# A change to a kernel

A Trainium2 kernel in raw Bass. Each change is traced through the code before it is run; then its result is given, and at the end why.

## The inputs

From the reference program:

~~~python
D_MODEL = 1024
BATCH = 1
SEQ = 512
DEPTH = 1
N_META = 16
M_HEADS = 4
M_HEAD_DIM = D_MODEL // 8
M_WIDTH = M_HEADS * M_HEAD_DIM
M_CHUNK = 64
CONV_WIDTH = 4
A_HEADS = 8
A_HEAD_DIM = D_MODEL // 16
A_WIDTH = A_HEADS * A_HEAD_DIM
KV_RANK = D_MODEL // 8
IDX_HEADS = 4
IDX_DIM = 64
IDX_SCALE = (IDX_HEADS * IDX_DIM) ** -0.5
TOPK_MAX = 256
Q_BLOCK = 128
REL_BUCKETS = 32
REL_MAX_EXACT = 16
REL_MAX_DIST = 128
N_EXPERTS = 16
N_GROUPS = 4
TOPK_EXPERTS = 2
D_EXPERT = D_MODEL // 2
DN_ALPHA = (2 * DEPTH) ** 0.25
DN_BETA = (8 * DEPTH) ** -0.25
IN_SPLITS = (M_WIDTH, M_WIDTH, M_WIDTH, M_WIDTH, M_HEADS, M_HEADS,
             A_WIDTH, KV_RANK, IDX_HEADS * IDX_DIM, IDX_DIM, IDX_HEADS,
             D_MODEL, D_MODEL)
N_IN = sum(IN_SPLITS)
kernel_name = 'hybrid_mlstm_dsa_moe_deepnorm'
_drawn_inputs = setup_inputs
def setup_inputs(seed: int = 0) -> dict:
    key = jax.random.key(seed)
    ks = jax.random.split(key, 26)
    nrm = lambda k, shape, s: jax.random.normal(k, shape, jnp.float32) * s
    gain = lambda k, shape: 1.0 + nrm(k, shape, 0.02)
    L, D, E = DEPTH, D_MODEL, N_EXPERTS
    b_if = jnp.concatenate([nrm(ks[5], (L, M_HEADS), 0.1),
                            jnp.linspace(3.0, 6.0, M_HEADS)[None] + nrm(ks[6], (L, M_HEADS), 0.1)], axis=-1)
    return {
        'x': nrm(ks[0], (BATCH, SEQ, D), 1.0),
        'meta_tokens': nrm(ks[1], (N_META, D), 1.0),
        'ln_in_g': gain(ks[2], (D,)),
        'ln_in_b': nrm(ks[3], (D,), 0.02),
        'w_in': nrm(ks[4], (L, D, N_IN), D ** -0.5),
        'conv_w': nrm(ks[7], (L, CONV_WIDTH, 2 * M_WIDTH), CONV_WIDTH ** -0.5),
        'b_if': b_if,
        'mnorm_g': gain(ks[8], (L, M_WIDTH)),
        'kv_norm_g': gain(ks[9], (L, KV_RANK)),
        'w_uk': nrm(ks[10], (L, A_HEADS, KV_RANK, A_HEAD_DIM), KV_RANK ** -0.5),
        'w_uv': nrm(ks[11], (L, A_HEADS, KV_RANK, A_HEAD_DIM), KV_RANK ** -0.5),
        'w_branch_m': nrm(ks[12], (L, M_WIDTH, D), M_WIDTH ** -0.5),
        'w_branch_a': nrm(ks[13], (L, A_WIDTH, D), A_WIDTH ** -0.5),
        'w_out': nrm(ks[14], (L, D, D), D ** -0.5 * DN_BETA),
        'ln1_g': gain(ks[15], (L, D)),
        'ln1_b': nrm(ks[16], (L, D), 0.02),
        'w_router': nrm(ks[17], (D, E), D ** -0.5),
        'b_router': nrm(ks[18], (E,), 0.01),
        'w_gate': nrm(ks[19], (L, E, D, D_EXPERT), D ** -0.5),
        'w_up': nrm(ks[20], (L, E, D, D_EXPERT), D ** -0.5),
        'w_down': nrm(ks[21], (L, E, D_EXPERT, D), D_EXPERT ** -0.5 * DN_BETA),
        'ln2_g': gain(ks[22], (L, D)),
        'ln2_b': nrm(ks[23], (L, D), 0.02),
        'rel_bias': nrm(ks[24], (REL_BUCKETS, A_HEADS), 0.2),
    }
def setup_inputs(seed=0):
    import zlib
    import numpy as np
    out = dict(_drawn_inputs(seed))
    spreads = {}
    factors = {'mnorm_g': 4.464, 'kv_norm_g': 4.53, 'ln2_g': 2.823, 'ln2_b': 2.909}
    for name, (base, spread) in spreads.items():
        noise = np.random.default_rng([zlib.crc32(name.encode()), seed]).standard_normal(out[name].shape)
        drawn = base * np.exp(spread * noise) if base else spread * noise
        out[name] = jnp.asarray(drawn.astype(out[name].dtype))
    for name, factor in factors.items():
        out[name] = (out[name] * factor).astype(out[name].dtype)
    return out
~~~

## The kernel

This version passes the check below. Parts that the changes do not touch are left out, as marked.

~~~python
import math
from contextlib import ExitStack
import numpy as np
import concourse.bass as bass
from concourse import mybir
F32 = mybir.dt.float32
F32R = mybir.dt.float32r
F16 = mybir.dt.float16
BF16 = mybir.dt.bfloat16
I32 = mybir.dt.int32
U32 = mybir.dt.uint32
ALU = mybir.AluOpType
ACT = mybir.ActivationFunctionType
AX = mybir.AxisListType
P = 128
D = 1024
KC = D // P
S = 512
TT = S // P
META = 16
T = META + S
MH = 4
MW = MH * P
CONV = 4
AH, AD = 8, 64
R = 128
# ... lines 27 to 46 left out
STRIP = T
HALF = T // 2
# ... lines 49 to 64 left out
def build(nc, a, onehot, router_const, entries, no_token, slot_numbers, out, h_dram, table_dram, h1_dram, list_dram, y_dram):
    w_in = a["w_in"][0].rearrange("(c p) n -> p c n", p=P)
    with ExitStack() as ctx:
        base = 16640
        def at(name, shape, dtype, kb):
            return nc.alloc_sbuf_tensor_at(name, shape, dtype, offset=base + int(kb * 1024))
        def sem(name):
            return ctx.enter_context(nc.semaphore(name))
# ... lines 73 to 76 left out
        def little(name, shape, dtype=F32):
            nonlocal small_at
            n = int(np.prod(shape[1:])) * (2 if dtype in (BF16, F16) else 4)
            t = at(name, shape, dtype, small_at)
            small_at += -(-n // 32) * 32 / 1024
            assert small_at <= 62, small_at
            return t
        ident = little("ident", [P, P])
# ... lines 85 to 105 left out
        rsum = little("rsum", [P, AH])
# ... lines 107 to 111 left out
        hscl = little("hscl", [P, TT * MH])
        total2 = little("total2", [P, TT])
        negmu2 = little("negmu2", [P, TT])
        spread2 = little("spread2", [P, TT])
        var2 = little("var2", [P, TT])
        relb = little("relb", [BUCKETS, AH])
        tri_rank = little("tri_rank", [P, P], BF16)
        ones_b = little("ones_b", [P, P], BF16)
        mv1 = little("mv1", [P, TT, 2])
        rstd1 = little("rstd1", [P, TT])
        brout = little("brout", [P, NE])
        rconst = little("rconst", [P, 2 * NE + GROUPS])
# ... lines 124 to 133 left out
        A0 = 62.0
        hT_hi = at("hT_hi", [P, KC, T], F32R, A0)
        hT_lo = at("hT_lo", [P, KC, T], F32R, A0 + 16.5)
        kT = at("kT", [P, MH, T], F32, A0 + 34)
# ... lines 138 to 152 stand in the diff
        cacc = at("cacc", [P, 2, T], F32, A0 + 106.25)
        dw = at("dw", [P, 2, (TT * (TT + 1) // 2) * P + S], F32, A0 + 94)
        md = at("md", [P, S], F32, A0 + 108)
        qidxT = at("qidxT", [P, IH // 2, S], F32, A0 + 110.5)
        kidx2 = at("kidx2", [P, T], F32, A0 + 114.5)
        score = at("score", [P, S], F32, A0 + 116.5625)
        smallT = at("smallT", [P, T], F32, A0 + 118.625)
        c_tok = at("c_tok", [P, TT + 1, R], F32, A0 + 120.75)
        cT = at("cT", [P, T], F32, A0 + 123.25)
# ... lines 162 to 176 stand in the diff
        gates = [at(f"gate{i}", [P, S], F32, A0 + (69.5 + 2 * i if i < 12 else 108 + 2 * (i - 12))) for i in range(2 * KC)]
        hm_hi = at("hm_hi", [P, MH, S], F32R, A0 + 34)
        hm_lo = at("hm_lo", [P, MH, S], F32R, A0 + 42)
# ... lines 180 to 215 left out
        low = [ctx.enter_context(nc.psum_tensor(f"low{i}", [P, 1024], F32)) for i in range(2)]
        bank = [low[0][:, 0:512], low[0][:, 512:1024], low[1][:, 0:512], low[1][:, 512:1024]]
        wide = [ctx.enter_context(nc.psum_tensor(f"wide{i}", [P, 1024], F32)) for i in range(2)]
        bank += [wide[0][:, 0:512], wide[0][:, 512:1024], wide[1][:, 0:512], wide[1][:, 512:1024]]
        names = """
            const_done vec_step act_step pool_step zero_done
            table_in wuk_loaded table_done table_out strips_loaded
            load_consts load_late
            var_ready rstd_ready xn_ready xt_done hi_x lo_x affine_m xm_ready shift_ready h_ready h_stored
            hi_ready lo_ready
            block_done block_out kv_done kv_out
# ... lines 227 to 236 stand in the diff
            late_consts z_added var1_ready rstd1_ready h1t_done h1t_used h1t_out h1_ready h1_stored gained
            router_done scores_ready chosen_ready  dest_ready  listed lists_loaded lists_ready
            m_hi_ready m_lo_ready m_used xe_done xe_hi_ready xe_lo_ready gate_ready hid_ready hd_done
# ... lines 240 to 256 left out
        U_GATE = len(units)
        GATE_ORDER = [6, 7, 0, 1, 2, 3, 4, 5]
# ... lines 259 to 261 left out
        for half in range(2):
            for name in ("w_branch_m", "w_branch_a"):
                w = a[name][0].rearrange("(k p) n -> p k n", p=P)
                units.append([(w[:, :, half * 512:half * 512 + 512], 0, 512)])
        U_OUT = len(units)
        w_out = a["w_out"][0].rearrange("(k p) n -> p k n", p=P)
        for half in range(2):
            for kh in range(2):
                units.append([(w_out[:, kh * 4:kh * 4 + 4, half * 512:half * 512 + 512], 0, 512)])
# ... lines 271 to 283 stand in the diff
            if u == 0:
                return q["kv_done"], 1
            if u < U_GATE:
                return q["block_done"], B_QI + 2 * u
            if u < U_BR:
                return q["block_done"], gate_block(u - U_GATE) + 2
# ... lines 290 to 292 left out
        def expert_unit(e, part):
            if part < 4:
                w = a["w_gate" if part < 2 else "w_up"][0]
                half = w[bass.ds(e, 1), (part % 2) * (D // 2):(part % 2 + 1) * (D // 2), :]
                return half.rearrange("o (k p) n -> p (o k) n", p=P)
            half = a["w_down"][0][bass.ds(e, 1), :, (part % 2) * (D // 2):(part % 2 + 1) * (D // 2)]
# ... lines 299 to 301 left out
        def both_halves(t):
            return t.rearrange("p (x y) -> p x y", x=2)[:, :, 0:HALF]
        def in_halves(t):
            return t.rearrange("p (x y) -> p x y", x=2)
        def logits_at(m):
            qb = m // AH
            if qb < TT - 1:
                return bank[4 + m % 4][:, 0:META + P * (qb + 1)]
            return wide[m % 2][:, 512 - META:512 + S]
        block = ctx.enter_context(nc.Block())
        @block.sync
        def _(sp):
# ... lines 314 to 341 left out
            for u in range(RAW + 1, U_GATE):
                load(u)
                if u == 4:
# ... lines 345 to 350 stand in the diff
            for stored in table_stored:
                sp.wait_ge(stored, 16 * AH // 2)
            for h in range(AH):
# ... lines 354 to 360 stand in the diff
                    sp.wait_ge(q["heads_lo"], 2 * MH)
                    for i in range(TT):
                        sp.dma_start(h1[:, i, :], h_dram[i * P:(i + 1) * P, :]).then_inc(q["h_loaded"], 16)
# ... lines 364 to 414 left out
        def _(pool):
            step = Chain(pool, q["pool_step"])
            nc.gpsimd.memset(raw[:, 0, :], 0.0).then_inc(q["zero_done"], 1)
            pool.wait_ge(q["zero_done"], 1)
            step(nc.gpsimd.memset(mhalf[:, :], -0.5))
            step(nc.gpsimd.memset(css[:, :], 1.0))
            step(nc.gpsimd.memset(ones_b[:, :], 1.0))
            step(nc.gpsimd.memset(tri_rank[:, :], 1.0))
            step(nc.gpsimd.affine_select(out=tri_rank[:, :], in_=tri_rank[:, :], compare_op=ALU.is_ge, fill=0.0,
                                         base=-1, pattern=[[1, P]], channel_multiplier=-1))
            step(nc.gpsimd.memset(ident[:, :], 0.0))
            step(nc.gpsimd.affine_select(out=ident[:, :], in_=ident[:, :], compare_op=ALU.not_equal, fill=1.0,
                                         base=0, pattern=[[-1, P]], channel_multiplier=1))
            nc.gpsimd.tensor_copy(ident_b[:, :], ident[:, :]).then_inc(q["const_done"], 1)
# ... lines 429 to 437 left out
            step(nc.gpsimd.affine_select(out=tri_qs[:, :], in_=tri_qs[:, :], compare_op=ALU.is_ge, fill=NOT_CAUSAL,
                                         base=0, pattern=[[-1, P]], channel_multiplier=1))
            step(nc.gpsimd.memset(tri_st[:, :], 0.0))
            step(nc.gpsimd.affine_select(out=tri_st[:, :], in_=tri_st[:, :], compare_op=ALU.is_ge, fill=NEG_MASK,
                                         base=0, pattern=[[1, P]], channel_multiplier=-1))
            step(nc.gpsimd.memset(mask[:, 0:P], 0.0))
            step(nc.gpsimd.affine_select(out=mask[:, 0:P], in_=mask[:, 0:P], compare_op=ALU.is_ge, fill=NEG_MASK,
                                         base=0, pattern=[[-1, P]], channel_multiplier=1))
# ... lines 446 to 459 left out
            for stored in table_stored:
                pool.wait_ge(stored, 16 * AH // 2)
# ... lines 462 to 542 left out
        def _(act):
            step = Chain(act, q["act_step"])
            def split_hi(u):
# ... lines 546 to 548 left out
                nc.scalar.activation(w_hi[:, u % SPL, :], raw[:, u % RAW, :], ACT.Copy).then_inc(q["hi_ready"], 1)
            def tables_out(h0):
                for h in (h0, h0 + 1):
# ... lines 552 to 554 left out
                    nc.scalar.activation(ftab[:, h % 4, :], wide[h % 2][:, 0:FX], ACT.Copy).then_inc(q["table_out"], 1)
# ... lines 556 to 560 left out
            for i in range(TT):
                act.wait_ge(q["shift_ready"], i + 1)
                nc.scalar.activation(xn[:, i, :], xn[:, i, :], ACT.Identity, bias=shift0[:, i:i + 1], scale=rstd[:, i:i + 1]).then_inc(q["xn_ready"], 1)
            split_hi(0)
            act.wait_ge(q["load_consts"], 16 * 2)
            for c in range(KC):
                act.wait_ge(q["xt_done"], c + 1)
                if c % 2:
                    nc.scalar.activation(hT_hi[:, c, META:T], bank[4 + c % 4][:, :], ACT.Identity,
                                         bias=lnb[:, c:c + 1], scale=lng[:, c:c + 1]).then_inc(q["hi_x"], 1)
# ... lines 571 to 575 left out
                nc.scalar.activation(hT_hi[:, c, META:T], tmpT[:, c % 2, :], ACT.Copy).then_inc(q["hi_x"], 1)
            act.wait_ge(q["affine_m"], 1)
            nc.scalar.activation(hT_hi[:, :, 0:META], tmpM[:, :, :], ACT.Copy).then_inc(q["hi_x"], 1)
            split_hi(1)
            tables_store(0)
            act.wait_ge(q["block_done"], B_SMALL + 1)
            step(nc.scalar.activation(kidx2[0:64, :].rearrange("p (x y) -> p x y", x=2), both_halves(low[0][0:64, :]), ACT.Copy))
            step(nc.scalar.activation(kidx2[64:128, :].rearrange("p (x y) -> p x y", x=2), both_halves(low[0][0:64, :]), ACT.Copy))
            nc.scalar.activation(smallT[64:128, :].rearrange("p (x y) -> p x y", x=2), both_halves(low[0][64:128, :]), ACT.Copy).then_inc(q["block_out"], 1)
            act.wait_ge(q["block_out"], 1)
            act.wait_ge(q["kv_done"], 1)
            nc.scalar.activation(in_halves(cT[:, :]), both_halves(low[1][:, :]), ACT.Copy).then_inc(q["kv_out"], 1)
# ... lines 588 to 604 left out
            def evac(b, dst, func=ACT.Copy):
                act.wait_ge(q["block_done"], b + 1)
                src = bank[b % 2][:, :]
                if len(dst.shape) == 3:
                    src = bank[b % 2][:, 0:dst.shape[1] * dst.shape[2]].rearrange("p (x y) -> p x y", x=dst.shape[1])
                elif len(dst.shape) == 4:
                    src = src.rearrange("p (x y z) -> p x y z", x=dst.shape[1], y=dst.shape[2])
                nc.scalar.activation(dst, src, func).then_inc(q["block_out"], 1)
# ... lines 613 to 627 left out
            def conv_in(i):
                b = B_KM + i
                if i >= 2:
                    act.wait_ge(q["conv_done"], i - 1)
                else:
                    act.wait_ge(q["const_done"], 3)
                act.wait_ge(q["block_done"], b + 1)
                nc.scalar.activation(in_halves(pre[:, i % 2, CONV - 1:]), both_halves(wide[i % 2][:, :]), ACT.Copy).then_inc(q["block_out"], 1)
            def silu(i):
                act.wait_ge(q["conv_done"], i + 1)
                dst = (kT if i < MH else qT)[:, i % MH, :]
                nc.scalar.activation(dst, cacc[:, i % 2, :], ACT.Silu).then_inc(q["silu_done"], 1)
            evac(B_QA, qaT[:, 0, :])
            evac(B_QA + 1, qaT[:, 1, :])
            index_relu(0)
            split_hi(4)
            evac(B_QA + 2, qaT[:, 2, :])
            evac(B_QA + 3, qaT[:, 3, :])
            index_relu(1)
            split_hi(5)
# ... lines 648 to 670 stand in the diff
            act.wait_ge(q["const_done"], 3)
            for n in range(2):
                for t2 in range(2):
                    evac(B_V + 2 * n + t2, v_ext[:, 2 * t2:2 * t2 + 2, 2 * n:2 * n + 2, 0:P])
# ... lines 675 to 678 left out
            nc.scalar.activation(v_ext[0:META, TT, :, 0:P], bank[3][0:META, :].rearrange("p (x y) -> p x y", x=MH), ACT.Copy).then_inc(q["vm_ready"], 1)
            act.wait_ge(q["m_ready"], 1)
            nc.scalar.activation(rows[64:68, 0, :], rows[64:68, 0, :], ACT.Exp, scale=-1.0).then_inc(q["em_ready"], 1)
            for i in range(MH):
# ... lines 683 to 691 stand in the diff
                    if h == 0:
                        act.wait_ge(q["ut_ready"], 1)
                    if h >= 2:
                        act.wait_ge(q["block_done"], B_NUM + 2 * (h - 1))
# ... lines 696 to 702 left out
                if h == 0:
                    evac(B_EARLY, gates[2 * GATE_ORDER[0] + 1][:, :], ACT.Sigmoid)
                if h:
                    for t2 in range(2):
                        b = B_NUM + 2 * (h - 1) + t2
                        evac(b, num[:, 2 * t2:2 * t2 + 2, h - 1, :])
            def gate_out(n):
# ... lines 710 to 716 stand in the diff
                for i in range(4):
                    h = 4 * (n % 2) + i
                    act.wait_ge(q["l_ready"], 4 * n + i + 1)
                    nc.scalar.activation(prob[:, h, 0:w], prob[:, h, 0:w], ACT.Exp, scale=-1.0, bias=nmax[:, h:h + 1],
                                         accum_out=psums[:, h:h + 1]).then_inc(q["e_ready"], 1)
            exps(0)
            for n in range(2 * TT):
# ... lines 724 to 730 stand in the diff
                    exps(n + 1)
                if n < 2:
                    split_hi(U_GATE + n + 2)
            for i in range(MH):
                act.wait_ge(q["hm_ready"], MH)
                nc.scalar.activation(hm_hi[:, i, :], oT[:, i, :], ACT.Copy).then_inc(q["heads_hi"], 1)
            for i in range(MH):
                act.wait_ge(q["ha_ready"], 2 * TT)
                nc.scalar.activation(ha_hi[:, i, :], h_aT[:, i, :], ACT.Copy).then_inc(q["heads_hi"], 1)
# ... lines 740 to 742 left out
            for half in range(2):
                for i in range(4):
                    c = 4 * half + i
                    act.wait_ge(q["y_ready"], c + 1)
                    nc.scalar.activation(yT_hi[:, c, :], yf[:, c % 2, :], ACT.Copy).then_inc(q["y_hi"], 1)
# ... lines 748 to 752 left out
            def m_split_hi(n, j=0):
# ... lines 754 to 760 left out
                nc.scalar.activation(m_hi[n % MS][:, :], (m_spare if is_last(n, j) else m_raw[slot])[:, :], ACT.Copy).then_inc(q["m_hi_ready"], 1)
# ... lines 762 to 764 left out
            def turned_out(i):
# ... lines 766 to 768 left out
                nc.scalar.activation(h1T[:, i % 2, :], wide[i % 2][:, :], ACT.Copy).then_inc(q["h1t_out"], 1)
# ... lines 770 to 781 left out
            nc.scalar.activation(tmp_r[0][:, :, :], bank[0][:, 0:TT * NE].rearrange("p (i x) -> p i x", i=TT), ACT.Sigmoid).then_inc(q["scores_ready"], 1)
            m_split_hi(MS - 1)
            def xe_hi_out(e):
                act.wait_ge(q["xe_done"], e + 1)
                nc.scalar.activation(xe_hi[:, :, :], wide[1][:, :].rearrange("p (c x) -> p c x", c=KC), ACT.Copy).then_inc(q["xe_hi_ready"], 1)
# ... lines 787 to 789 left out
            def hd_hi_out(e):
                act.wait_ge(q["hd_done"], e + 1)
                nc.scalar.activation(hd_hi[:, :, :], bank[3][:, :].rearrange("p (c x) -> p c x", c=F // P), ACT.Copy).then_inc(q["hd_hi_ready"], 1)
            def result_out(slot, used, stored):
                act.wait_ge(q["m_used"], used)
                act.wait_ge(q["ye_free"], stored)
                nc.scalar.activation(ye[slot][:, :], wide[0][:, :], ACT.Copy).then_inc(q["y_out"], 1)
# ... lines 797 to 823 left out
            for half in range(2):
                act.wait_ge(q["m_used"], MU * NE - 1 + half)
                nc.scalar.activation(ye[1][:, half * 512:half * 512 + 512], bank[4 + half][:, :], ACT.Copy).then_inc(q["y_out"], 1)
# ... lines 827 to 849 left out
        def _(pe):
            def take(b):
                pe.wait_ge(q["block_out"], max(b - 1, 1))
                return bank[b % 2]
# ... lines 854 to 862 left out
            def by_channel(outp, u, m, lo, hi):
                wh, wl = has(u)
                for k in range(KC):
                    mm = product(outp, (wh[:, k, m:m + P], wl[:, k, m:m + P]),
                                 (hT_hi[:, k, lo:hi], hT_lo[:, k, lo:hi]), k == 0, k == KC - 1)
                return mm
            def all_tokens(pair, u, m):
                wh, wl = has(u)
                for k in range(KC):
                    for half in range(2):
                        lo = half * HALF
# ... lines 874 to 910 left out
            all_tokens(low[0], 0, 0).then_inc(q["block_done"], 1)
            all_tokens(low[1], 0, R).then_inc(q["kv_done"], 1)
            def channel_unit(u, b):
                for m in range(2):
                    by_channel(take(b + m)[:, :], u, m * P, META, T).then_inc(q["block_done"], 1)
            def conv_unit(u, c):
                for m in range(2):
                    if c == 0 and m == 0:
                        pe.wait_ge(q["relu_ready"], 2 * IH)
                    pe.wait_ge(q["block_out"], B_KM + c + m - 1)
                    all_tokens(wide[(c + m) % 2], u, m * P).then_inc(q["block_done"], 1)
            def index_scores(n):
                if n:
                    pe.wait_ge(q["relu_ready"], 4 * n)
                for i in range(IH):
                    lo = (i % 2) * 64
# ... lines 927 to 930 left out
            by_channel(take(B_QI)[:, :], 1, 0, META, T).then_inc(q["block_done"], 1)
# ... lines 932 to 936 left out
            by_channel(take(B_QI + 1)[:, :], 1, P, META, T).then_inc(q["block_done"], 1)
# ... lines 938 to 943 left out
            channel_unit(2, B_QA)
            pe.wait_ge(q["table_out"], AH)
            pe.wait_ge(q["block_out"], B_QI + 2)
            index_scores(0)
            channel_unit(3, B_QA + 2)
            index_scores(1)
            pe.wait_ge(q["widx_ready"], 1)
            for i in range(TT):
# ... lines 952 to 966 stand in the diff
                    o = take(B_V + 2 * n + t2)
                    for t in range(2):
                        lo = META + (2 * t2 + t) * P
                        mm = by_token(o[:, t * 256:(t + 1) * 256], 8 + n, 0, 256, lo, lo + P)
                    mm.then_inc(q["block_done"], 1)
                    if n == 0 and t2 == 1:
                        pe.wait_ge(q["block_out"], B_V)
                        index_scores(2)
            channel_unit(10, B_O)
            channel_unit(11, B_O + 2)
            pe.wait_ge(q["em_ready"], 1)
            for i in range(TT + 1):
                n, lo = (P, META + (i - 1) * P) if i else (META, 0)
                nc.tensor.transpose(bank[2][0:n, 320 + 4 * i:324 + 4 * i], rows[64:68, 1, lo:lo + n], ident[64:68, 64:68])
# ... lines 981 to 990 stand in the diff
                if h < MH:
                    if h:
                        pe.wait_ge(q["d_ready"], h)
                        pe.wait_ge(q["w_ready"], h)
                    nc.tensor.matmul(bank[3][:, :], sel_row[64:68, h, :], rows[64:68, 2, META:T], start=True, stop=True).then_inc(q["negm_done"], 1)
                    nc.tensor.matmul(bank[4][0:META, :], kT[:, h, 0:META], qT[:, h, META:T], start=True, stop=True)
                    for j in range(TT):
                        o = bank[5][:, :] if j == 0 else bank[6][:, 0:384] if j == 1 else bank[7][:, 0:256] if j == 2 else bank[7][:, 256:384]
                        mm = nc.tensor.matmul(o, kT[:, h, META + j * P:META + (j + 1) * P], qT[:, h, META + j * P:T], start=True, stop=True)
                    mm.then_inc(q["st_done"], 1)
                if h == 0:
                    by_channel(take(B_EARLY)[:, :], U_GATE, P, META, T).then_inc(q["block_done"], 1)
                if h:
                    g = h - 1
                    pe.wait_ge(q["w_ready"], h)
                    for i in range(TT):
                        if i % 2 == 0:
                            o = take(B_NUM + 2 * g + i // 2)
                        oo = o[:, (i % 2) * (P + 1):(i % 2 + 1) * (P + 1)]
                        nc.tensor.matmul(oo, dw[0:META, g % 2, DOFF[TT] + i * P:DOFF[TT] + (i + 1) * P], v_ext[0:META, TT, g, :], start=True, stop=False)
                        for j in range(i + 1):
                            lo = DOFF[j] + (i - j) * P
# ... lines 1013 to 1070 stand in the diff
                    mm.then_inc(q["block_done"], 1)
# ... lines 1072 to 1083 stand in the diff
            pe.wait_ge(q["block_out"], B_END)
            for half in range(2):
                for br in range(2):
                    u = U_BR + 2 * half + br
# ... lines 1088 to 1090 left out
                    for i in range(4):
                        if half and br == 0:
# ... lines 1093 to 1241 left out
        def _(dve):
# ... lines 1243 to 1308 left out
            def index_sum(n):
                qb, w = n + 1, P * (n + 2)
# ... lines 1311 to 1332 left out
            def conv(i):
                cb = (i + MH) % (2 * MH)
                dve.wait_ge(q["block_out"], B_KM + i + 1)
                if i >= 2:
                    dve.wait_ge(q["silu_done"], i - 1)
# ... lines 1338 to 1344 left out
                ins.then_inc(q["conv_done"], 1)
# ... lines 1346 to 1382 left out
            for h in range(MH):
# ... lines 1384 to 1391 left out
                scale = float(P ** -0.5)
# ... lines 1393 to 1396 left out
                v.scalar_tensor_tensor(out=wm, in0=bank[4][0:META, :], scalar=scale, in1=wm, op0=ALU.mult, op1=ALU.mult).then_inc(q["w_ready"], 1)
            dve.wait_ge(q["block_out"], B_NUM + 2 * MH)
# ... lines 1399 to 1411 left out
            dve.wait_ge(q["block_done"], B_NUM + 2 * MH)
# ... lines 1413 to 1422 left out
            def biased(n):
                qb = n // 2
                w = META + P * (qb + 1)
                for i in range(4):
                    h = 4 * (n % 2) + i
                    dve.wait_ge(q["logits_done"], 4 * n + i + 1)
                    if n >= 2 and i == 0:
                        dve.wait_ge(q["block_done"], B_PT + 4 * (n - 1))
                    v.tensor_tensor_reduce(out=prob[:, h, 0:w], in0=logits_at(4 * n + i)[:, 0:w],
                                           in1=strips[:, h, STRIP - w:STRIP], scale=-1.0, scalar=3.0e38, op0=ALU.add, op1=ALU.min,
# ... lines 1433 to 1449 stand in the diff
                if n + 1 < 2 * TT:
                    biased(n + 1)
                if n:
# ... lines 1453 to 1460 stand in the diff
            for i in range(MH):
                dve.wait_ge(q["heads_hi"], i + 1)
# ... lines 1463 to 1470 left out
            for half in range(2):
                for i in range(4):
# ... lines 1473 to 1476 left out
                    v.tensor_tensor(ytmp[:, i, :], bank[4 + i][:, :], gates[c][:, :], ALU.mult).then_inc(q["bm_ready"], 1)
# ... lines 1478 to 1497 left out
            def add_part(half, i, part_at):
                dve.wait_ge(q["z_part"], part_at)
                part = h1[:, i, half * 512:(half + 1) * 512]
                v.scalar_tensor_tensor(out=part, in0=part, scalar=ALPHA, in1=bank[i if half else 4 + i][:, :], op0=ALU.mult, op1=ALU.add).then_inc(q["z_added"], 1)
                dve.wait_ge(q["z_added"], 4 * half + i + 1)
# ... lines 1503 to 1525 left out
            pair = pairs[:, :, :]
# ... lines 1527 to 1565 left out
            def lists_out(e0, e1):
                n = e1 - e0
                dve.wait_ge(q["router_done"], 2 + e1)
                pair = bank[2][:, 2 * e0:2 * e1].rearrange("p (e x) -> p e x", x=2)
# ... lines 1570 to 1693 left out
~~~

## The check

Each version is built for the chip and then run in the instruction-level simulator with its race detector on. The run must end, and the outputs must be finite and agree with the reference within bounds. A version can fail by a data race, a semaphore race, a deadlock, NaN or inf, wrong values, a read of memory that it has not written, or a refusal by the build. The simulator fills memory that was never written with NaN and refuses most reads of bytes that still belong to an earlier tile.

## Change 1, to the kernel above

~~~diff
--- before.py
+++ after.py
@@ -138,15 +138,15 @@
         qT = at("qT", [P, MH, T], F32, A0 + 42.5)
         v_ext = at("v_ext", [P, TT + 1, MH, P + 1], F32, A0 + 51)
         oT = at("oT", [P, MH, S], F32, A0 + 61.5)
-        q_lat = at("q_lat", [P, AH, S], F32, A0 + 69.5)
+        khT = at("khT", [P, AH // 2, T], F32, A0 + 69.5)
         gbc = at("gbc", [P, D], F32, A0 + 69.5)
         bbc = at("bbc", [P, D], F32, A0 + 73.5)
         xm = at("xm", [META, D], F32, A0 + 77.5)
         tmpT = at("tmpT", [P, 2, S], F32, A0 + 81.5)
-        wuk = at("wuk", [P, AH, AD], F32, A0 + 81.5)
+        wuk = at("wuk", [P, AH, AD], F32, A0 + 136.5)
         kvg = at("kvg", [P, R], F32, A0 + 139)
-        qaT = at("qaT", [P, AH // 2, S], F32, A0 + 85.5)
-        num = at("num", [P, TT, MH, P + 1], F32, A0 + 85.5)
+        qaT = at("qaT", [P, AH // 2, S], F32, A0 + 77.75)
+        num = at("num", [P, TT, MH, P + 1], F32, A0 + 85.75)
         xn = at("xn", [P, TT, D], F32, A0 + 94)
         relu = at("relu", [P, IH, S], F32, A0 + 94)
         pre = at("pre", [P, 2, CONV - 1 + T], F32, A0 + 102)
@@ -162,15 +162,16 @@
         mask = at("mask", [P, (TT * (TT + 1) // 2) * P], BF16, A0 + 125.5)
         rows = at("rows", [P, 3, T], F32, A0 + 128)
         sel_row = at("sel_row", [P, MH, P], F32, A0 + 134.25)
-        wukT = at("wukT", [P, AH // 2, P], F32, A0 + 136.5)
         tmpM = at("tmpM", [P, KC, META], F32, A0 + 138.5)
         strips = at("strips", [P, AH, STRIP], F32, A0 + 34)
         hn = at("hn", [P, TT, MW], F32, A0 + 94)
         pT = at("pT", [P, TT, AH // 2, P], F32, A0 + 51)
-        pTm = at("pTm", [META, AH // 2, P], F32, A0 + 59)
-        prob = at("prob", [P, AH, STRIP], F32, A0 + 85.5)
-        o_lat = at("o_lat", [P, AH // 2, P], F32, A0 + 102.5)
-        wuv = at("wuv", [P, AH, AD], F32, A0 + 118.5)
+        pTm = at("pTm", [P, P], F32, A0 + 59)
+        prob = at("prob", [P, AH, STRIP], F32, A0 + 85.75)
+        wuv = at("wuv", [P, AH, AD], F32, A0 + 142.25)
+        v_h = at("v_h", [P, TT, AH * AD], F32, A0 + 128)
+        v_m = at("v_m", [P, 2, AD], F32, A0 + 136)
+        pm = at("pm", [P, 2, P], F32, A0 + 59.5)
         h_aT = at("h_aT", [P, AH // 2, S], F32, A0 + 136.5)
         ftab = at("ftab", [P, 4, FX], F32, A0 + 51)
         oneh = at("oneh", [BUCKETS, FX], F32, A0 + 139.5)
@@ -227,10 +228,10 @@
              fabs_ready ckv_done css_ready cvar_ready crs_ready c_ready ct_done ct_ready
             wt_done widx_ready idx_done relu_ready relu_used mask_ready
             m_ready em_ready ut_done ut_ready
-             silu_done conv_done wukt_done wukt_ready
+             silu_done conv_done kh_done kh_out vh_done vh_out
             negm_done st_done md_ready d_ready w_ready
             hvar_ready hrs_ready hn_ready hnt_done hm_ready
-            logits_done l_ready e_ready p_ready  ptm_done ptm_ready pv_done olat_ready uv_done ha_ready
+            logits_done l_ready e_ready p_ready  pm_ready ptm_done ptm_ready pv_done ha_ready
             heads_hi heads_lo
             bm_done ba_done bm_ready y_ready y_hi y_lo
             z_part h_loaded  vm_ready
@@ -271,13 +272,14 @@
         NU = len(units)
         def unit3(t, slot, u):
             return t[:, slot, :].rearrange("p (c n) -> p c n", c=KC if u < U_BR else 4)
-        B_SMALL, B_QI, B_QA, B_KM, B_QM, B_V, B_O, B_QLAT = 0, 1, 3, 7, 11, 15, 19, 23
-        B_EARLY = B_QLAT + AH
+        B_SMALL, B_QI, B_QA, B_KM, B_QM, B_V, B_O, B_EARLY = 0, 1, 3, 7, 11, 15, 19, 23
         B_NUM = B_EARLY + 1
-        B_PT = B_NUM + 2 * MH + 3
+        B_VH = B_NUM + 2 * MH
+        B_GATE = B_VH + TT + 1
+        B_PT = B_GATE + 3
         B_END = B_PT + TT * AH + 12
         def gate_block(n):
-            return B_NUM + 2 * MH + 2 * n - 1 if n < 2 else B_PT + TT * AH + 2 * (n - 2)
+            return B_GATE + 2 * n - 1 if n < 2 else B_PT + TT * AH + 2 * (n - 2)
         DOFF = [0, 512, 896, 1152, 1280]
         MOFF = [0, P, 3 * P, 6 * P]
         def last_use(u):
@@ -345,6 +347,7 @@
                     sp.wait_ge(q["hi_x"], KC + 1)
                     sp.wait_ge(q["lo_x"], KC + 1)
                     sp.dma_start(wuk[:, :, :], a["w_uk"][0].rearrange("h r d -> r h d")).then_inc(q["wuk_loaded"], 16)
+                    sp.dma_start(wuv[:, :, :], a["w_uv"][0].rearrange("h r d -> r h d")).then_inc(q["wuk_loaded"], 16)
             for u in range(U_GATE, U_GATE + 2):
                 load(u)
             sp.wait_ge(q["st_done"], MH)
@@ -354,7 +357,6 @@
                 src = bass.AP(tensor=table_dram.tensor, offset=table_dram.offset + h * P * FX + P - 1,
                               ap=[[FX - 1, P], [1, STRIP]])
                 sp.dma_start(strips[:, h, :], src).then_inc(q["strips_loaded"], 16)
-            sp.dma_start(wuv[:, :, :], a["w_uv"][0].rearrange("h r d -> r h d")).then_inc(q["strips_loaded"], 16)
             for u in range(U_GATE + 2, NU):
                 load(u)
                 if u == U_BR + 2:
@@ -648,23 +650,28 @@
             act.wait_ge(q["ct_done"], 1)
             step(nc.scalar.activation(cT[:, META:T], bank[3][:, :], ACT.Copy))
             nc.scalar.activation(cT[:, 0:META], bank[2][:, 288:288 + META], ACT.Copy).then_inc(q["ct_ready"], 1)
-            act.wait_ge(q["wukt_done"], 1)
-            nc.scalar.activation(wukT[:, :, :], bank[3][:, :].rearrange("p (x y) -> p x y", x=AH // 2), ACT.Copy).then_inc(q["wukt_ready"], 1)
+            def keys_out(p2):
+                act.wait_ge(q["kh_done"], p2 + 1)
+                nc.scalar.activation(in_halves(khT[:, p2, :]), both_halves(low[1][:, :]), ACT.Copy, scale=AD ** -0.5).then_inc(q["kh_out"], 1)
             conv_in(0)
             conv_in(1)
+            keys_out(0)
             split_hi(6)
             conv_in(2)
             conv_in(3)
+            keys_out(1)
             split_hi(7)
             silu(0)
             silu(1)
             conv_in(4)
             conv_in(5)
+            keys_out(2)
             split_hi(8)
             silu(2)
             silu(3)
             conv_in(6)
             conv_in(7)
+            keys_out(3)
             split_hi(9)
             silu(4)
             silu(5)
@@ -683,9 +690,6 @@
                 evac(B_O + i, oT[:, i, :], ACT.Sigmoid)
                 if i % 2:
                     split_hi(U_GATE + i // 2)
-            for h in range(AH):
-                act.wait_ge(q["block_done"], B_QLAT + h + 1)
-                nc.scalar.activation(q_lat[:, h, :], bank[(B_QLAT + h) % 2][:, :], ACT.Copy, scale=AD ** -0.5).then_inc(q["block_out"], 1)
             for h in range(MH + 1):
                 if h < MH:
                     act.wait_ge(q["md_ready"], h + 1)
@@ -710,7 +714,11 @@
                 b = gate_block(n)
                 evac(b, gates[2 * GATE_ORDER[n]][:, :], ACT.Sigmoid)
                 evac(b + 1, gates[2 * GATE_ORDER[n] + 1][:, :], ACT.Sigmoid)
-            evac(B_NUM + 2 * MH, gates[2 * GATE_ORDER[0]][:, :], ACT.Sigmoid)
+            for i in range(TT):
+                evac(B_VH + i, v_h[:, i, :])
+            act.wait_ge(q["block_done"], B_VH + TT + 1)
+            nc.scalar.activation(v_m[:, :, :], bank[(B_VH + TT) % 2][:, 0:2 * AD].rearrange("p (x y) -> p x y", x=2), ACT.Copy).then_inc(q["block_out"], 1)
+            evac(B_GATE, gates[2 * GATE_ORDER[0]][:, :], ACT.Sigmoid)
             gate_out(1)
             def exps(n):
                 w = META + P * (n // 2 + 1)
@@ -724,7 +732,7 @@
                 act.wait_ge(q["ptm_done"], n + 1)
                 if n:
                     act.wait_ge(q["pv_done"], n)
-                nc.scalar.activation(pTm[:, :, :], bank[2][0:META, :].rearrange("p (x y) -> p x y", x=4), ACT.Copy).then_inc(q["ptm_ready"], 1)
+                nc.scalar.activation(pTm[:, :], bank[2][:, 0:P], ACT.Copy).then_inc(q["ptm_ready"], 1)
                 for i in range(4):
                     evac(B_PT + 4 * n + i, pT[:, 0:n // 2 + 1, i, :])
                 if n + 1 < 2 * TT:
@@ -952,15 +960,24 @@
                 nc.tensor.transpose(bank[3][:, i * P:(i + 1) * P], c_tok[:, i, :], ident[:, :])
             nc.tensor.transpose(bank[2][:, 288:288 + META], c_tok[0:META, TT, :], ident[0:META, 0:META]).then_inc(q["ct_done"], 1)
             conv_unit(4, 0)
-            pe.wait_ge(q["wuk_loaded"], 16)
-            pe.wait_ge(q["ct_ready"], 1)
-            for p2 in range(AH // 2):
-                mm = nc.tensor.transpose(bank[3][:, p2 * P:(p2 + 1) * P], wuk[:, 2 * p2:2 * p2 + 2, :].rearrange("p a b -> p (a b)"), ident[:, :])
-            mm.then_inc(q["wukt_done"], 1)
+            def keys(p2):
+                if p2 == 0:
+                    pe.wait_ge(q["wuk_loaded"], 32)
+                    pe.wait_ge(q["ct_ready"], 1)
+                else:
+                    pe.wait_ge(q["kh_out"], p2)
+                for half in range(2):
+                    mm = nc.tensor.matmul(bank[2 + half][:, 0:HALF], wuk[:, 2 * p2:2 * p2 + 2, :].rearrange("p a b -> p (a b)"),
+                                          cT[:, half * HALF:(half + 1) * HALF], start=True, stop=True)
+                mm.then_inc(q["kh_done"], 1)
+            keys(0)
             conv_unit(5, 2)
+            keys(1)
             conv_unit(6, 4)
+            keys(2)
             conv_unit(7, 6)
-            pe.wait_ge(q["wukt_ready"], 1)
+            keys(3)
+            pe.wait_ge(q["kh_out"], AH // 2)
             for n in range(2):
                 by_token(bank[3][:, 256 * n:256 * (n + 1)], 8 + n, 0, 256, 0, P)
                 for t2 in range(2):
@@ -981,10 +998,6 @@
             for i in range(TT):
                 mm = nc.tensor.transpose(bank[2][:, 340 + 4 * i:344 + 4 * i], rows[64:68, 0, META + i * P:META + (i + 1) * P], ident[64:68, 64:68])
             mm.then_inc(q["ut_done"], 1)
-            for h in range(AH):
-                lo = (h % 2) * 64
-                nc.tensor.matmul(take(B_QLAT + h)[:, :], wukT[lo:lo + 64, h // 2, :], qaT[lo:lo + 64, h // 2, :],
-                                 start=True, stop=True).then_inc(q["block_done"], 1)
             pe.wait_ge(q["vm_ready"], 1)
             pe.wait_ge(q["silu_done"], 2 * MH)
             for h in range(MH + 1):
@@ -1013,58 +1026,61 @@
                             mm = nc.tensor.matmul(oo, dw[:, g % 2, lo:lo + P], v_ext[:, j, g, :], start=False, stop=(j == i))
                         if i % 2:
                             mm.then_inc(q["block_done"], 1)
-            by_channel(take(B_NUM + 2 * MH)[:, :], U_GATE, 0, META, T).then_inc(q["block_done"], 1)
+            for i in range(TT):
+                nc.tensor.matmul(take(B_VH + i)[:, :], cT[:, META + i * P:META + (i + 1) * P], wuv[:, :, :].rearrange("p a b -> p (a b)"),
+                                 start=True, stop=True).then_inc(q["block_done"], 1)
+            o = take(B_VH + TT)
+            for h in range(AH):
+                lo = 32 * (h % 4)
+                mm = nc.tensor.matmul(o[lo:lo + 32, (h // 4) * AD:(h // 4 + 1) * AD], cT[:, 0:32], wuv[:, h, :], start=True, stop=True)
+            mm.then_inc(q["block_done"], 1)
+            by_channel(take(B_GATE)[:, :], U_GATE, 0, META, T).then_inc(q["block_done"], 1)
             channel_unit(U_GATE + 1, gate_block(1))
             for h in range(MH):
                 pe.wait_ge(q["hn_ready"], TT * MH)
                 for i in range(TT):
                     mm = nc.tensor.transpose(bank[4 + h][:, i * P:(i + 1) * P], hn[:, i, h * P:(h + 1) * P], ident[:, :])
                 mm.then_inc(q["hnt_done"], 1)
-            def logits(n):
+            def logits(n, pl):
                 qb = n // 2
                 nr = P * (qb + 1)
-                for i in range(4):
-                    h = 4 * (n % 2) + i
+                heads = (2 * pl, 2 * pl + 1)
+                for i in heads:
                     m = 4 * n + i
                     if m >= (TT - 1) * AH:
                         pe.wait_ge(q["l_ready"], m - 1)
                     elif m >= 4:
                         pe.wait_ge(q["l_ready"], m - 3)
-                    o = logits_at(m)
-                    qs = q_lat[:, h, qb * P:(qb + 1) * P]
-                    if qb < TT - 1:
-                        nc.tensor.matmul(o, qs, cT[:, 0:META + nr], start=True, stop=False)
-                    else:
-                        nc.tensor.matmul(o[:, 0:META], qs, cT[:, 0:META], start=True, stop=True)
-                        nc.tensor.matmul(o[:, META:META + nr], qs, cT[:, META:META + nr], start=True, stop=False)
+                pair = 2 * (n % 2) + pl
+                lows = [(i, 64 * (i % 2), logits_at(4 * n + i)) for i in heads]
+                if qb < TT - 1:
+                    for i, lo, o in lows:
+                        nc.tensor.matmul(o, qaT[lo:lo + 64, pair, qb * P:(qb + 1) * P], khT[lo:lo + 64, pair, 0:META + nr], start=True, stop=False)
+                else:
+                    for i, lo, o in lows:
+                        nc.tensor.matmul(o[:, 0:META], qaT[lo:lo + 64, pair, qb * P:(qb + 1) * P], khT[lo:lo + 64, pair, 0:META], start=True, stop=True)
+                    for i, lo, o in lows:
+                        nc.tensor.matmul(o[:, META:META + nr], qaT[lo:lo + 64, pair, qb * P:(qb + 1) * P], khT[lo:lo + 64, pair, META:META + nr], start=True, stop=False)
+                for i, lo, o in lows:
                     nc.tensor.matmul(o[:, META:META + nr], ident_b[:, :], mask[:, MOFF[qb]:MOFF[qb] + nr], start=False, stop=True).then_inc(q["logits_done"], 1)
-            def from_latent(n):
-                pe.wait_ge(q["olat_ready"], n + 1)
-                for i in range(4):
-                    h = 4 * (n % 2) + i
-                    lo = (i % 2) * 64
-                    mm = nc.tensor.matmul(bank[3][lo:lo + 64, (i // 2) * P:(i // 2 + 1) * P], wuv[:, h, :], o_lat[:, i, :], start=True, stop=True)
-                mm.then_inc(q["uv_done"], 1)
             pe.wait_ge(q["hm_ready"], MH)
             pe.wait_ge(q["mask_ready"], TT - 1)
-            pe.wait_ge(q["block_out"], B_QLAT + AH)
-            logits(0)
-            pe.wait_ge(q["strips_loaded"], 16 * (AH + 1))
+            logits(0, 0)
+            logits(0, 1)
+            pe.wait_ge(q["block_out"], B_GATE)
             for n in range(2 * TT):
                 qb = n // 2
                 if n + 1 < 2 * TT:
-                    logits(n + 1)
+                    logits(n + 1, 0)
                 if n:
                     pe.wait_ge(q["ptm_ready"], n)
+                pe.wait_ge(q["pm_ready"], n + 1)
+                nc.tensor.transpose(bank[2][:, 0:P], pm[:, n % 2, :], ident[:, :]).then_inc(q["ptm_done"], 1)
+                if n + 1 < 2 * TT:
+                    logits(n + 1, 1)
                 for i in range(4):
                     h = 4 * (n % 2) + i
                     pe.wait_ge(q["p_ready"], 4 * n + i + 1)
-                    mm = nc.tensor.transpose(bank[2][0:META, i * P:(i + 1) * P], prob[:, h, 0:META], ident[:, :])
-                mm.then_inc(q["ptm_done"], 1)
-                if n:
-                    from_latent(n - 1)
-                for i in range(4):
-                    h = 4 * (n % 2) + i
                     o = take(B_PT + 4 * n + i)
                     for j in range(qb + 1):
                         mm = nc.tensor.transpose(o[:, j * P:(j + 1) * P], prob[:, h, META + j * P:META + (j + 1) * P], ident[:, :])
@@ -1072,12 +1088,16 @@
                 if n:
                     pe.wait_ge(q["ha_ready"], n)
                 pe.wait_ge(q["ptm_ready"], n + 1)
-                nc.tensor.matmul(bank[3][:, :], c_tok[0:META, TT, :], pTm[:, :, :], start=True, stop=False)
-                pe.wait_ge(q["block_out"], B_PT + 4 * n + 4)
-                for j in range(qb + 1):
-                    mm = nc.tensor.matmul(bank[3][:, :], c_tok[:, j, :], pT[:, j, :, :], start=False, stop=(j == qb))
+                place = lambda i: bank[2 + i // 2][64 * (i % 2):64 * (i % 2) + 64, 2 * P:3 * P]
+                for i in range(4):
+                    nc.tensor.matmul(place(i), v_m[32 * i:32 * i + META, n % 2, :], pTm[32 * i:32 * i + META, :], start=True, stop=False)
+                for pl in range(2):
+                    pe.wait_ge(q["block_out"], B_PT + 4 * n + 2 * pl + 2)
+                    for j in range(qb + 1):
+                        for i in (2 * pl, 2 * pl + 1):
+                            h = 4 * (n % 2) + i
+                            mm = nc.tensor.matmul(place(i), v_h[:, j, h * AD:(h + 1) * AD], pT[:, j, i, :], start=False, stop=(j == qb))
                 mm.then_inc(q["pv_done"], 1)
-            from_latent(2 * TT - 1)
             for g in range(2, 8):
                 channel_unit(U_GATE + g, gate_block(g))
             pe.wait_ge(q["ha_ready"], 2 * TT)
@@ -1433,17 +1453,21 @@
                                            accum_out=nmax[:, h:h + 1]).then_inc(q["l_ready"], 1)
             def heads_out(n):
                 qb = n // 2
-                dve.wait_ge(q["uv_done"], n + 1)
+                dve.wait_ge(q["pv_done"], n + 1)
+                heads_at = low[1][:, :]
                 v.tensor_copy(h_aT[:, 2 * (n % 2):2 * (n % 2) + 2, qb * P:(qb + 1) * P],
-                              bank[3][:, 0:2 * P].rearrange("p (i x) -> p i x", i=2)).then_inc(q["ha_ready"], 1)
+                              heads_at.rearrange("p (i x) -> p i x", i=2)[:, :, 2 * P:3 * P]).then_inc(q["ha_ready"], 1)
             def weights(n):
                 w = META + P * (n // 2 + 1)
                 lo = 4 * (n % 2)
                 dve.wait_ge(q["e_ready"], 4 * n + 4)
                 step(v.reciprocal(rsum[:, lo:lo + 4], psums[:, lo:lo + 4]))
+                v.tensor_tensor(pm[:, n % 2, :].rearrange("p (i x) -> p i x", i=4), prob[:, lo:lo + 4, 0:32],
+                                rsum[:, lo:lo + 4].rearrange("p (i o) -> p i o", o=1).to_broadcast([P, 4, 32]), ALU.mult).then_inc(q["pm_ready"], 1)
+                dve.wait_ge(q["pm_ready"], n + 1)
                 for i in range(4):
-                    v.tensor_scalar(prob[:, lo + i, 0:w], prob[:, lo + i, 0:w], rsum[:, lo + i:lo + i + 1], None, ALU.mult).then_inc(q["p_ready"], 1)
-            dve.wait_ge(q["strips_loaded"], 16 * (AH + 1))
+                    v.tensor_scalar(prob[:, lo + i, META:w], prob[:, lo + i, META:w], rsum[:, lo + i:lo + i + 1], None, ALU.mult).then_inc(q["p_ready"], 1)
+            dve.wait_ge(q["strips_loaded"], 16 * AH)
             biased(0)
             weights(0)
             for n in range(2 * TT):
@@ -1453,8 +1477,6 @@
                     heads_out(n - 1)
                 if n + 1 < 2 * TT:
                     weights(n + 1)
-                dve.wait_ge(q["pv_done"], n + 1)
-                v.tensor_copy(o_lat[:, :, :], bank[3][:, :].rearrange("p (i x) -> p i x", i=4)).then_inc(q["olat_ready"], 1)
                 if n < 2:
                     split_lo(U_GATE + n + 2)
             heads_out(2 * TT - 1)
~~~

### Trace

1. Hunks in order.
- Layout: khT replaces q_lat at 69.5. wuk moves to 136.5, qaT to 77.75, num and prob to 85.75. wukT and o_lat go. wuv moves to 142.25. v_h is added at 128, v_m at 136, pm at 59.5, and pTm becomes [P, P].
- Names: kh, vh and pm semaphores come in; wukt, olat and uv go.
- Block numbers: QLAT goes, B_VH (5 blocks) and B_GATE come in.
- SP: wuv is loaded beside wuk; strips_loaded loses one DMA.
- ACT: keys_out, v_h/v_m evacuations, a new pTm copy.
- PE: keys(), value blocks, paired logits, one pm transpose, PV in banks 2 and 3.
- DVE: heads_out reads low[1]; weights builds pm; the o_lat copy goes.

2. Bytes (KiB from A0). khT is 4·528·4 = 8.25, so 69.5 to 77.75. qaT ends at 85.75. num is 8256 B, ending at 93.8125, below xn/relu/dw at 94. prob is 16.5, ending at 102.25. v_h spans 128 to 136 and v_m 136 to 136.5. pTm is 59 to 59.5 and pm 59.5 to 60.5. wuv is 142.25 to 144.25, inside h_aT (136.5 to 144.5). Its absolute end is 16640 + 206.25·1024 = 227840, under 229376.

3. Does any new overlap clash in time? qaT covers part of xm and tmpT. Its first write follows a block that uses hT_hi and hT_lo, which are made from those tiles. khT covers gbc and bbc; their last reader is in left-out lines. relu (94) overwrites xn before keys_out, which suggests that the h work is finished, but the exact wait is not printed. oneh starts at 139.5; the strip DMA needs about 655 columns, ending near 142.06. FX itself is not printed.

4. v_h lands on rows and sel_row. Their printed late readers are the PE transposes and the negm matmuls, all before B_VH in PE order, and the Trainium skill's TensorE page states that matmuls complete in program order. ACT writes v_h only after `block_done` 33. That closes it. wuv under h_aT closes likewise: the first h_aT write waits for pv_done 1, after the value blocks.

5. Block numbers: EARLY 23, NUM 24 to 31, VH 32 to 36, GATE 37, gate_block(1) 38 and 39, PT 40, END 84. `take(36)` gives bank[0], and ACT reads `bank[(B_VH + TT) % 2]` = bank[0]. last_use of U_GATE is 36+2 = 38, which is met after block 37. For U_GATE+1 it is 40. The PE wait `block_out, B_GATE` = 37 means that v_m is out. All agree.

6. Keys. PE conv_unit(4), then keys(0); ACT conv_in 0 and 1, then keys_out(0). keys(1) waits kh_out 1, and keys(2), keys(3) follow the same pattern. Conv uses banks 4 to 7, keys banks 2 and 3 at columns 0:264. bank[3] is reused for meta V after `kh_out` 4. The wait `wuk_loaded` 32 is the full sum of two DMAs, so partial counts cannot satisfy it. The key rows a·64+d match qaT's pair layout, and the scale AD^-0.5 is applied once.

7. Meta values. Head h writes o[32(h%4):+32, (h//4)·64:+64] with K=128. h=4 clears bits of quadrant 0 after h=0, but the clear leaves the data and neither accumulates further. All 128 partitions by 128 columns are written before ACT reads. v_m[32i:32i+16, n%2] is thus head 4(n%2)+i. pm holds prob[:, lo:lo+4, 0:32], already written since w is at least 144, so its transpose has head i at row 32i. Are starts at 96 legal? The TensorE page allows 0/32/64/96 for both row and column tiles. K=16 fits the strip.

8. Logits waits. n=1: m=4..7 need l_ready 1..4, from biased(0). n=6, second pair: m=26 and 27 need l_ready 25 and 26, which biased(6) gives from the first pair; it also needs block_done 60, reached by PE trip n=4. n=7, second pair: l_ready 29 and 30 come from biased(7) on the first pair, in DVE trip 6 before heads_out(5). No cycle. The two row tiles, 0 and 64, write different banks in every trip.

9. PV. place(0) and place(1) are bank 2 partitions 0-63 and 64-127; place(2) and place(3) the same in bank 3. Each start clears only its own quadrants, so the groups do not erase each other; no transpose enters bank 2 between start and stop. Wait 40+4n+2 covers the two pT evacuations of the first pair, +4 the second. ACT overwrites pT and pTm after pv_done n. heads_out's columns 256:384 of both banks match h_aT pairs and halves.
The v_m matmuls use row tiles 0 and 32 into one bank but different quadrants. The PSUM page measured the error for one bank × quadrant, while its vendor quotation is stricter; some risk remains.

10. pm slots. weights(n+2) overwrites slot n%2 after biased(n+2) waited block_done 40+4(n+1), which follows the pm transpose of n. The tensor_scalar write of META:32 follows the pm read by `dve.wait_ge(q["pm_ready"], n + 1)`. Meta columns of prob are no longer normalised, and PE no longer reads them.

11. Can the pm transpose into bank 2 [0:128] meet heads_out(n-1) reading bank 2 [256:384]? For n ≤ 6, heads_out(n-1) follows biased(n+1), which needs logits(n+1, 1), issued after the transpose; closed. For n=7 there is no biased(8). PE waits only ptm_ready 7 and pm_ready 8; DVE runs heads_out(6) after weights(7) and pv_done 7. Nothing orders the two: same bank, disjoint bytes. In time, DVE first does four tensor_scalar operations of up to 512 columns after pm_ready 8, while PE has one 128-column transpose, so they probably stay apart. ACT's pTm read and the DVE read share bank 2 unordered as well.

12. Is byte-disjoint sharing of a bank plausible under this check? The printed lists_out reads bank[2][:, 2*e0:2*e1] after router_done 2+e1, which looks like reading while later columns are still being filled; the PE side is left out. This only weakens the suspicion of step 11. No bytes are shared in step 11, so values stay right either way.

13. strips_loaded: eight DMAs, DVE waits 16·8. PE's own wait went with its reason, since wuv now travels under wuk_loaded. Any left-out wait on the old count is not visible.

14. Weighing: counts, layouts and arithmetic agree. The riskiest new access is the n=7 transpose into bank 2 beside heads_out(6); no line orders it, only disjoint columns and the four DVE operations keep it apart. Next come the partition-96 operands and the mixed row tiles. The forecast is a pass, with a bank conflict as the main alternative.

Verdict before the run: it passes the check (chance of passing: 64 in 100).

### Result

The version failed with a data race.

~~~text
PsumBankConflict: PSUM bank conflict (core 0): DVE READ(low1) and the earlier Activation READ(low1) both use PSUM bank 2, partitions 0-31, and nothing orders them: the earlier instruction is Activation instruction #173 and engine DVE is only synchronized with Activation instructions through #172.
Prior Instruction I-1298 : ACT Activation wait:S[pv_done]>=1 out=[dt.float32@pTm_136_set:[[128, 128], [1, 128]]] in=[dt.float32@low1_set:[[1024, 128], [1, 128]], 0, 1, 0] func=ActivationFunctionType.Copy  update:S[ptm_ready]++1
Current Instruction I-5726 : DVE TensorCopy wait:S[pv_done]>=1 out=[dt.float32@h_aT_142_set:[[2048, 128], [512, 2], [1, 128]]] in=[dt.float32@low1_set+256:[[1024, 128], [512, 2], [1, 128]]]  update:S[ha_ready]++1
~~~

## Trying a fix

Step 11 found this in its closing sentence. I-1298 is the `pTm` copy of n=1 and I-5726 is `heads_out(0)`; both wait only for `pv_done` 1. A wait in `heads_out` for the next trip's `ptm_ready` also closes the transpose pair at n=7.

~~~diff
--- before.py
+++ after.py
@@ -1455,4 +1455,5 @@
                 qb = n // 2
                 dve.wait_ge(q["pv_done"], n + 1)
+                dve.wait_ge(q["ptm_ready"], min(n + 2, 2 * TT))
                 heads_at = low[1][:, :]
                 v.tensor_copy(h_aT[:, 2 * (n % 2):2 * (n % 2) + 2, qb * P:(qb + 1) * P],
~~~

`heads_out(n)` now starts after the `pTm` copy of n+1, hence after its transpose. The transpose of n+2 waits for `pm_ready` n+3, which DVE gives only later. No cycle appears: the awaited copy needs `pv_done` n+1 and a transpose whose `pm_ready` came a trip earlier. The count is capped at 8 for the last call. What remains is a second fault further on, such as the final phase's left-out tiles or the mixed row tiles. Chance of passing: 85 in 100.

The patched version passed the check.

The pass confirms the added wait. It cures the fault, though the patched version was not run on a chip; that the n=7 pair needed closing was not tested alone. DVE now holds `heads_out` and the following `weights` until the copy ends. An Activation wait for `ha_ready` n before the copy of n, which was not run, would mend only the copy's pair. "both wait only for `pv_done` 1": Activation also waits for `ptm_done` 2.

## Why change 1 failed

The deciding rule is that two engines may not use one bank × quadrant unordered, even when both read and the bytes are disjoint. The Trainium skill's PSUM page states it. Before the change `heads_out` read only bank 3, so the `pTm` copy in bank 2 needed no order with it. On silicon that page measured such overlapping reads as an error with mostly wrong reader data. Whether these two overlap in time was not run.

The trace in hindsight. Step 11 named the failing pair in its last sentence but never followed it. It traced only the PE transpose, closed n ≤ 6 for that access alone, and left the doubt at n=7. `biased(2)` orders the transpose of n=1 before `heads_out(0)` but not the Activation copy that reads it, so the failing pair already exists at n=1.

Step 12 assumed that disjoint columns might satisfy the check, by analogy with `lists_out`, whose PE side it had not seen. Its "values stay right either way" is false for a chip, since wrong data was measured in colliding reads even at disjoint columns. Step 14 then counted disjoint columns and four DVE operations as protection. Running time is not an order.

The n=7 suspicion, the transpose write against `heads_out(6)`, holds in the code, but the run stopped before it. In the patched version `heads_out(6)` waits for `ptm_ready` 8, which follows both the transpose and the copy of n=7. The mixed row tiles of step 9 are still there, and the check passed them.

To carry over. When a change moves an access into a PSUM bank that another engine also uses, list every access by each engine to that bank × quadrant, reads included, and find the wait, or chain of waits, that orders each pair of accesses from different engines at every trip. Disjoint columns and likely timing order nothing.
